# A change to a kernel

A Trainium2 kernel in raw Bass. Each change is traced through the code before it is run; then its result is given, and at the end why.

## The inputs

From the reference program:

~~~python
D_MODEL = 1024
BATCH = 1
SEQ = 256
DEPTH = 1
A_HEADS = 8
A_HEAD_DIM = 64
A_WIDTH = A_HEADS * A_HEAD_DIM
MOBA_BLOCK = 256
MOBA_TOPK = 3
MOBA_Q_CHUNK = 32
REL_BUCKETS = 32
REL_MAX_DIST = 128
B_HEADS = 8
B_HEAD_DIM = 64
B_WIDTH = B_HEADS * B_HEAD_DIM
DECAY_LORA = 64
AAA_LORA = 64
GATE_LORA = 160
GN_EPS = 64e-5
COL_A = 3 * A_WIDTH
COL_B = 3 * B_WIDTH + DECAY_LORA + AAA_LORA + GATE_LORA
COL_G = 2 * D_MODEL
TOTAL_IN = COL_A + COL_B + COL_G
PEER_HEADS = 8
PEER_NKEYS = 128
PEER_EXPERTS = PEER_NKEYS * PEER_NKEYS
PEER_TOPK = 16
PEER_QDIM = 256
PEER_HALF = PEER_QDIM // 2
PEER_CHUNK = 128
RMS_EPS = 1e-6
NEG = -1e30
kernel_name = 'moba_rwkv7_peer_hybrid'
_drawn_inputs = setup_inputs
def setup_inputs(seed: int = 0) -> dict:
    key = jax.random.key(seed)
    ks = jax.random.split(key, 26)
    f32 = jnp.float32
    L = DEPTH
    def nrm(k, shape, scale):
        return jax.random.normal(k, shape, f32) * scale
    ratio = jnp.arange(B_WIDTH, dtype=f32) / (B_WIDTH - 1)
    return {
        'x': nrm(ks[0], (BATCH, SEQ, D_MODEL), 1.0),
        'norm1_g': 1.0 + nrm(ks[1], (L, D_MODEL), 0.02),
        'w_in': nrm(ks[2], (L, D_MODEL, TOTAL_IN), D_MODEL ** -0.5),
        'rwkv_mu': jax.random.uniform(ks[3], (L, COL_B), f32),
        'w0': (-6.5 + 5.0 * ratio ** 0.85)[None, :] + nrm(ks[4], (L, B_WIDTH), 0.1),
        'w_lora_up': nrm(ks[5], (L, DECAY_LORA, B_WIDTH), 0.1),
        'a0': nrm(ks[6], (L, B_WIDTH), 0.1),
        'a_lora_up': nrm(ks[7], (L, AAA_LORA, B_WIDTH), AAA_LORA ** -0.5),
        'g_lora_up': nrm(ks[8], (L, GATE_LORA, B_WIDTH), GATE_LORA ** -0.5),
        'k_k': 0.85 + nrm(ks[9], (L, B_WIDTH), 0.05),
        'k_a': 1.0 + nrm(ks[10], (L, B_WIDTH), 0.05),
        'r_k': nrm(ks[11], (L, B_HEADS, B_HEAD_DIM), 0.1),
        'lnx_g': 1.0 + nrm(ks[12], (L, B_WIDTH), 0.02),
        'lnx_b': nrm(ks[13], (L, B_WIDTH), 0.02),
        'w_proj_a': nrm(ks[14], (L, A_WIDTH, D_MODEL), A_WIDTH ** -0.5),
        'w_proj_b': nrm(ks[15], (L, B_WIDTH, D_MODEL), B_WIDTH ** -0.5),
        'w_out': nrm(ks[16], (L, D_MODEL, D_MODEL), D_MODEL ** -0.5),
        'norm2_g': 1.0 + nrm(ks[17], (L, D_MODEL), 0.02),
        'peer_wq': nrm(ks[18], (L, D_MODEL, PEER_HEADS * PEER_QDIM), D_MODEL ** -0.5),
        'peer_subkeys': nrm(ks[19], (L, PEER_HEADS, 2, PEER_NKEYS, PEER_HALF), PEER_HALF ** -0.5),
        'peer_u': nrm(ks[20], (L, PEER_EXPERTS, D_MODEL), D_MODEL ** -0.5),
        'peer_v': nrm(ks[21], (L, PEER_EXPERTS, D_MODEL), 0.5),
        'rel_bias': nrm(ks[22], (A_HEADS, REL_BUCKETS), 0.5),
        'normf_g': 1.0 + nrm(ks[23], (D_MODEL,), 0.02),
    }
def setup_inputs(seed=0):
    import zlib
    import numpy as np
    out = dict(_drawn_inputs(seed))
    spreads = {}
    factors = {'lnx_g': 2.976, 'lnx_b': 2.873, 'normf_g': 2.902}
    for name, (base, spread) in spreads.items():
        noise = np.random.default_rng([zlib.crc32(name.encode()), seed]).standard_normal(out[name].shape)
        drawn = base * np.exp(spread * noise) if base else spread * noise
        out[name] = jnp.asarray(drawn.astype(out[name].dtype))
    for name, factor in factors.items():
        out[name] = (out[name] * factor).astype(out[name].dtype)
    return out
~~~

## The kernel

This version passes the check below. Parts that the changes do not touch are left out, as marked.

~~~python
import math
from contextlib import ExitStack
import concourse.bass as bass
from concourse import mybir
F32 = mybir.dt.float32
F32R = mybir.dt.float32r
F16 = mybir.dt.float16
U32 = mybir.dt.uint32
ALU = mybir.AluOpType
ACT = mybir.ActivationFunctionType
AX_X = mybir.AxisListType.X
P = 128
# ... lines 13 to 15 left out
KT = D // P
HEADS = 8
HD = 64
W = HEADS * HD
# ... lines 20 to 29 left out
LO_FIRST = 1
WIDE = list(range(18, 26))
PLAIN_UNITS = 6
NKEYS = 128
TOPK = 16
LO_QUERY = 3
# ... lines 36 to 45 left out
GATED_UNITS = NKEYS - FIRST
REPEATS = [P // tokens for tokens in GROUPS]
GATHERS = sum(GROUPS)
COLUMNS = [slice(0, GROUPS[0]), slice(GROUPS[0], GATHERS)]
PICKS_IN = 16 * (2 * sum(REPEATS) - 2)
# ... lines 51 to 63 left out
def block_program(nc, x_t, w_in, w_proj, w_out, w_q, u_t, u_rows, v_t, vecs, gain_row, lora_wa, lora_g, rel_bias_t, bucket_onehot,
                  consts, subkeys_t, out):
    with ExitStack() as ctx:
# ... lines 67 to 115 left out
        bias_dram = nc.dram_tensor("bias_rows", [HEADS, 512], F32, kind="Internal").ap()
# ... lines 117 to 156 left out
        Sb = area(0, 3072, HEADS, 384)
        vtokA = area(5120, 1024, NT, W)
        PT2 = area(7168, 1024, HEADS, P)
        PT01 = hot[:].rearrange("p a b c d -> p (a b c d)").rearrange("p (h k) -> p h k", h=HEADS)
# ... lines 161 to 205 left out
        cand = area(28160, HEADS * PAIRS, HEADS, PAIRS)
        bp = area(28160 + HEADS * PAIRS, P).bitcast(U32)
        bpf = area(28160 + HEADS * PAIRS + P, P)
# ... lines 209 to 238 left out
        lo_dve = sem("lo_made_by_vector")
        lo_pool = sem("lo_made_by_gpsimd")
# ... lines 241 to 294 left out
        staged_made, picks_in = sem("gathered_picks_staged"), sem("picks_and_rows_repeated")
# ... lines 296 to 303 left out
        U_OUT = U_PROJ + KT
        U_Q = U_OUT + KT
        U_U = U_Q + 2 * HEADS
        U_V = U_U + NKEYS
        def unit_bank(g):
            if g in MIX_AT:
                return MIX_AT.index(g) % 3
# ... lines 311 to 313 left out
        def value_slot(j):
            return lo[:, (U_V + j) % 4, :] if j < RAW else lo_pairs[j // 2 - 2][:, j % 2, :]
        def value_raw(j):
            return raw[:, (U_V + j) % 4, :] if j < RAW else raw_pairs[j // 2 - 2][:, j % 2, :]
# ... lines 318 to 325 left out
        def value_landing(j):
            w = (U_V + j) % 4
            return (landed[w], len(range(w, U_V, 4))) if j < RAW else (more_landed[j - RAW], 0)
        block = ctx.enter_context(nc.Block())
        @block.sync
        def _(sp):
# ... lines 332 to 342 left out
            sp.dma_start(con[:, C_M4:NCONST], consts[:, C_M4:NCONST]).then_inc(mask_in, 16)
            for g in range(RAW, U_PROJ):
                sp.wait_ge(unit_done, g - 3)
                load(w_in[g], g % 4)
                if g == BIAS_OUT:
                    sp.wait_ge(rows_sb, 1)
                    sp.dma_start(bias_dram, rowsb[0:HEADS, :]).then_inc(rows_out, 16)
                q = g - BIAS_IN
                if q == 0:
                    sp.wait_ge(rows_out, 16)
                if 0 <= q < 4:
                    h0, qt = 4 * (q // 2), q % 2
                    src = bass.AP(bias_dram.tensor, 512 * h0 + T - P - qt * P, [[1, P], [512, 4], [1, P + P * qt]])
                    sp.dma_start(Sb[:, h0:h0 + 4, P * qt:P * qt + P + P * qt], src).then_inc(bias_in, 16)
            for g in range(U_PROJ, U_OUT):
                sp.wait_ge(unit_done, g - 3)
                load(w_proj[g - U_PROJ], g % 4)
            for g in range(U_OUT, U_Q):
                sp.wait_ge(unit_done, g - 3)
                load(w_out[g - U_OUT], g % 4)
            for g in range(U_Q, U_U):
                sp.wait_ge(unit_done, g - 3)
                load(w_q[g - U_Q], g % 4)
                if g == U_Q + 3:
                    sp.wait_ge(h_made, 8)
                    sp.dma_start(subk, subkeys_t).then_inc(subk_in, 16)
            def load_expert(i, j):
                sp.wait_ge(unit_done, 4 * i + (U_U + j - 3))
                load(u_t[4 * i + j], (U_U + j) % 4)
            copies = [(n, times, q) for n, times in enumerate(REPEATS) for q in range(times)]
            def rows_repeated(n, times, q):
                tokens = GROUPS[n]
                sp.dma_start(repeated[n][tokens * q:tokens * q + tokens], repeated[n][0:tokens]).then_inc(picks_in, 16)
            def picks_spread(n, times, q):
                tokens, at = GROUPS[n], (P - TG, P - GROUPS[1])[n]
                sp.dma_start(picks[tokens * q:tokens * q + tokens, :, COLUMNS[n]],
                             staged[at:at + tokens, :, tokens * q:tokens * q + tokens]).then_inc(picks_in, 16)
            with sp.Fori(0, 2) as i:
                for j in range(RAW):
                    load_expert(i, j)
            sp.wait_ge(xrep_sb, 4)
            for m, copy in enumerate(copies):
                load_expert(2 + m // 4, m % 4)
                if copy[2]:
                    rows_repeated(*copy)
            with sp.Fori(2 + len(copies) // 4, SPREAD_AT) as i:
                for j in range(RAW):
                    load_expert(i, j)
            sp.wait_ge(staged_made, 2)
            sp.wait_ge(picks_ps, 3)
            for m, copy in enumerate(copies):
                load_expert(SPREAD_AT + m // 4, m % 4)
                picks_spread(*copy)
            with sp.Fori(SPREAD_AT + len(copies) // 4, NKEYS // 4) as i:
                for j in range(RAW):
                    load_expert(i, j)
            def load_value(u, j):
                sp.dma_start(value_raw(j), v_t[u]).then_inc(value_landing(j)[0], 16)
            for j in range(RAW):
                sp.wait_ge(unit_done, U_V + j - 3)
                load_value(j, j)
            sp.wait_ge(coef_made, GATED_UNITS + 2)
            for j in range(RAW, 2 * RAW):
                load_value(j, j)
            sp.dma_start(gain_all, gain_row.to_broadcast([P, D])).then_inc(gain_in, 16)
            with sp.Fori(1, NKEYS // 8) as i:
                for j in range(2 * RAW):
                    sp.wait_ge(unit_done, 8 * i + (U_V + j - 7))
                    load_value(8 * i + j, j)
            for tile in range(NT):
                sp.wait_ge(fin_sb, tile + 1)
                sp.dma_start(out_tiles[tile, :, 512:D], result[:, tile, 512:D]).then_inc(stored, 16)
            sp.wait_ge(stored, 64)
        @block.tensor
        def _(pe):
# ... lines 418 to 424 stand in the diff
                pe.wait_ge(lo_sem, lo_count)
            def product(ps, s, mh, ml, k0=0, k1=KT, tile_ready=None):
                for k in range(k0, k1):
                    if tile_ready:
                        tile_ready(k)
                    c = slice(P * k, P * k + P)
                    mm(ps, hi[:, s, c], mh[:, k, :], start=(k == k0), stop=False)
                    mm(ps, hi[:, s, c], ml[:, k, :], start=False, stop=False)
                    last = mm(ps, lo[:, s, c], mh[:, k, :], start=False, stop=(k == k1 - 1))
                return last
            def wide_product(bank, s, both, low_ready, tile_ready=None):
                for k in range(KT):
                    if tile_ready:
                        tile_ready(k)
                    mm(PS[:, bank, :], hi[:, s, P * k:P * k + P], both[:, k].rearrange("p s t -> p (s t)"), start=(k == 0),
                       stop=False, skip_group_check=True)
                pe.wait_ge(lo_pool, low_ready)
                for k in range(KT):
                    last = mm(PS[:, bank, 0:T], lo[:, s, P * k:P * k + P], both[:, k, 0, :], start=False, stop=(k == KT - 1),
                              skip_group_check=True)
                return last
            def spread_rms(bank):
                pe.wait_ge(root_made, 1)
                for t in range(NT):
                    last = mm(PS[:, bank, P * t:P * t + P], rms[:, t:t + 1].to_broadcast([P, P]), ident, start=True,
                              stop=True)
                last.then_inc(rms_ps, 1)
            def low_part_made(n):
                def wait(k):
                    if n == 0:
                        pe.wait_ge(xl_dve, k + 1)
                    elif k < XL_POOL:
                        pe.wait_ge(xl_pool, k + 1)
                    else:
                        pe.wait_ge(xl_dve, KT + k - XL_POOL + 1)
                return wait
            pe.sem_inc(act_evac, 2)
            pe.sem_inc(hot_ps, 2)
            pe.wait_ge(ones_made, 2)
            for _ in range(16):
                mm(PS[:, 3, 0:224], warm[:, 0:P], warm[:, 0:224], start=True, stop=True)
            for q in range(4):
                pe.wait_ge(sq_dve, q + 1)
                for k in (2 * q, 2 * q + 1):
                    last = mm(PS[:, 7, 0:T], ones, sq[:, k, :], start=(k == 0), stop=(k == KT - 1))
            last.then_inc(ss_ps, 1)
            def low_last(g):
                pe.wait_ge(hi_made, g + 1)
                for k in range(KT):
                    c = slice(P * k, P * k + P)
                    if g == 0:
                        pe.wait_ge(uh_made, k + 1)
                        pe.wait_ge(ul_made, k + 1)
                    mm(PS[:, g, 0:T], hi[:, g, c], uh[:, k, :], start=(k == 0), stop=False)
                    mm(PS[:, g, 0:T], hi[:, g, c], ul[:, k, :], start=False, stop=False)
                if g == 0:
                    pe.wait_ge(lo_dve, 1)
                else:
                    pe.wait_ge(lo_pool, g + 1 - LO_FIRST)
                for k in range(KT):
                    last = mm(PS[:, g, 0:T], lo[:, g, P * k:P * k + P], uh[:, k, :], start=False, stop=(k == KT - 1))
                last.then_inc(unit_done, 1)
            low_last(0)
            low_last(1)
            low_last(2)
            def in_unit(g, tile_ready=None):
                pe.wait_ge(hi_made, g + 1)
                if g not in WIDE:
                    pe.wait_ge(lo_pool, g + 1 - LO_FIRST)
                before = [p for p in range(g) if unit_bank(p) == unit_bank(g) and p not in range(26, 30)]
                if before and before[-1] in WIDE:
                    pe.wait_ge(halves_in, WIDE.index(before[-1]) + 1)
                elif before and before[-1] in MIX_AT:
                    pe.wait_ge(mix_made, MIX_AT.index(before[-1]) + 1)
                elif before:
# ... lines 500 to 502 left out
                if g in WIDE:
                    wide_product(unit_bank(g), g % 4, xb, g + 1 - LO_FIRST).then_inc(unit_done, 1)
# ... lines 505 to 575 left out
            def value_unit(g):
                splits_ready(g, lo_pool, g + 1 - LO_FIRST)
# ... lines 578 to 589 left out
            for h in range(HEADS):
# ... lines 591 to 646 left out
            pe.wait_ge(sc_sb, HEADS)
# ... lines 648 to 704 left out
            pe.wait_ge(pt_sb, 2 * HEADS)
# ... lines 706 to 724 left out
            for h in range(HEADS):
# ... lines 726 to 737 left out
            for g in range(U_PROJ, U_OUT):
                k = g - U_PROJ
                splits_ready(g, lo_pool, g + 1 - LO_FIRST)
# ... lines 741 to 746 left out
            for g in range(U_OUT, U_Q):
                k = g - U_OUT
                splits_ready(g, lo_pool, g + 1 - LO_FIRST)
# ... lines 750 to 755 left out
            def query_unit(i, j, tile_ready=None, first=False):
                pe.wait_ge(hi_made, 4 * i + (U_Q + j + 1))
                w, both_out = (U_Q + j) % 4, PS[:, j, :].rearrange("p (s t) -> p s t", s=2)
# ... lines 759 to 762 left out
                if first and j == 0:
                    pe.wait_ge(lo_dve, LO_FIRST + 1)
                elif first:
                    pe.wait_ge(lo_pool, U_Q - LO_FIRST + j)
                else:
                    pe.wait_ge(lo_dve, 4 * i + (U_Q + j + 1 + LO_DVE_Q))
# ... lines 769 to 789 left out
            with pe.Fori(2, 4) as i:
# ... lines 791 to 804 left out
            def expert_unit(i, j, tile_ready=None):
                pe.wait_ge(hi_made, 4 * i + (U_U + j + 1))
                w, o = (U_U + j) % 4, PS[:, U_BANKS[j], :]
# ... lines 808 to 812 left out
                pe.wait_ge(lo_pool, 4 * i + (LO_POOL_IN + j + 1))
# ... lines 814 to 836 left out
            evacs += U_U - U_Q
# ... lines 838 to 843 left out
            with pe.Fori(1, PICKS_AT + 1) as i:
# ... lines 845 to 852 left out
            with pe.Fori(PICKS_AT + 1, FIRST // 4) as i:
# ... lines 854 to 860 left out
            with pe.Fori(FIRST // 4 + 1, NKEYS // 4 - 2) as i:
# ... lines 862 to 864 left out
            for j in range(4):
                pe.wait_ge(coef_made, GATED_UNITS - 8 + j - 3 + 2)
                if GATED_UNITS - 8 + j < SECOND:
                    gated_unit(NKEYS // 4 - 2, j)
                else:
                    expert_unit(NKEYS // 4 - 2, j)
            for j in range(4):
                pe.wait_ge(coef_made, GATED_UNITS - 4 + j - 3 + 2)
                expert_unit(NKEYS // 4 - 1, j)
            def wide_value(j, c, start=False, u=8):
                return mm(PS[:, V_BANKS[c], 0:2 * TD].rearrange("p (s t) -> p s t", s=2),
                          hi[:, (U_V + j) % 4, P * c:P * c + P], coef_slot(u + j)[:, :, 0:TD], start=start, stop=False,
# ... lines 877 to 880 left out
            def value_ready(i, j):
                pe.wait_ge(hi_made, 8 * i + (U_V + j + 1))
                pe.wait_ge(gh_made, 8 * i + (j + 1))
                pe.wait_ge(gl_made, 8 * i + (j + 1))
            def whole_unit(i, j):
# ... lines 886 to 888 left out
                pe.wait_ge(lo_dve, 8 * i + (U_V + j + 1 + LO_DVE_V))
# ... lines 890 to 893 left out
            for c in range(KT - 1):
                if V_BANKS[c] in U_BANKS:
                    pe.wait_ge(coef_made, GATED_UNITS - 1 + U_BANKS.index(V_BANKS[c]))
                wide_value(0, c, start=True, u=0)
            pe.wait_ge(lo_pool, LO_POOL_V + 1)
# ... lines 899 to 906 left out
            pe.wait_ge(lo_pool, LO_POOL_V + 2)
# ... lines 908 to 912 left out
            with pe.Fori(1, NKEYS // 8 - 1) as i:
                for j in range(8):
                    whole_unit(i, j)
            final = NKEYS // 8 - 1
# ... lines 917 to 924 left out
            for c in range(KT):
# ... lines 926 to 929 left out
                if c == 0:
                    pe.wait_ge(lo_dve, 8 * final + (U_V + 7 + 1 + LO_DVE_V))
# ... lines 932 to 944 left out
        def _(act):
# ... lines 946 to 995 left out
            def gate_evac(*gs):
                for g in gs:
                    nc.scalar.activation(gate(GATE_AT.index(g)), finished(g), ACT.Sigmoid).then_inc(act_evac, 1)
            def gate_copy(*gs):
                for g in gs:
                    nc.scalar.copy(gate(GATE_AT.index(g)), finished(g)).then_inc(act_evac, 1)
# ... lines 1002 to 1012 left out
            nc.scalar.copy(rowsb[0:HEADS, :], PS[0:HEADS, 3, :]).then_inc(rows_sb, 1)
# ... lines 1014 to 1160 left out
            for g in range(U_OUT, U_Q):
# ... lines 1162 to 1167 left out
            def query_evac(i, j, cast=True):
                if cast:
                    hi_ahead(U_Q, i, j)
                act.wait_ge(unit_done, 4 * i + (U_Q + j + 1))
                nc.scalar.copy(qT[:, 4 * i + j, :], PS[:, j, T:2 * T]).then_inc(act_evac, 1)
            hi_ahead(U_Q, 0, 0)
# ... lines 1174 to 1182 left out
            with act.Fori(2, 4) as i:
# ... lines 1184 to 1193 left out
            def right_copy(i, j):
                act.wait_ge(unit_done, 4 * i + (U_U + j + 1))
# ... lines 1196 to 1200 left out
            for j in range(4):
                hi_ahead(U_U, 0, j)
# ... lines 1203 to 1210 left out
            with act.Fori(1, PICKS_AT) as i:
                for j in range(4):
                    hi_ahead(U_U, i, j)
                    right_copy(i, j)
                    first_half_gelu(i, j - 2)
            hi_ahead(U_U, PICKS_AT, 0)
            right_copy(PICKS_AT, 0)
            first_half_gelu(PICKS_AT, -2)
            hi_ahead(U_U, PICKS_AT, 1)
# ... lines 1220 to 1224 left out
            for j in (2, 3):
                hi_ahead(U_U, PICKS_AT, j)
                right_copy(PICKS_AT, j)
                first_half_gelu(PICKS_AT, j - 2)
            with act.Fori(PICKS_AT + 1, FIRST // 4) as i:
                for j in range(4):
                    hi_ahead(U_U, i, j)
# ... lines 1232 to 1242 left out
            def value_hi(i, j):
                arrival, before = value_landing(j % 8)
                act.wait_ge(arrival, 16 * (i + j // 8) + 16 * before + 16)
                nc.scalar.copy(hi[:, (U_V + j) % 4, :], value_raw(j % 8)).then_inc(hi_made, 1)
            def second_right_copy(i, j, last=False):
                if last and j >= 2:
                    value_hi(0, j - 2)
                else:
                    hi_ahead(U_U + FIRST, i, j)
                act.wait_ge(unit_done, 4 * i + (U_U + FIRST + j + 1))
# ... lines 1253 to 1265 left out
            with act.Fori(1, final - 2) as i:
# ... lines 1267 to 1276 left out
            def make_gh(i, j):
                act.wait_ge(unit_done, 4 * i + (U_V + j - 3))
# ... lines 1279 to 1290 left out
            act.wait_ge(unit_done, U_V)
# ... lines 1292 to 1296 left out
            with act.Fori(1, 3) as i:
# ... lines 1298 to 1301 left out
            with act.Fori(3, DOTS_DONE) as i:
                for j in range(8):
                    value_ahead(i, j)
            for j in range(4):
                value_ahead(DOTS_DONE, j)
            act.wait_ge(rows_used, LAST_DOT + 1)
            nc.scalar.activation(pick_dot[:, late_dots], pick_dot[:, late_dots], ACT.Gelu).then_inc(dots_gelu, 1)
            for j in range(4, 8):
                value_ahead(DOTS_DONE, j)
            with act.Fori(DOTS_DONE + 1, NKEYS // 8 - 1) as i:
                for j in range(8):
                    value_ahead(i, j)
            for j in range(6):
                value_ahead(NKEYS // 8 - 1, j)
            nc.scalar.preload_act_table(ACT.Sqrt)
            def squares(h, n):
                act.wait_ge(fin_ps, 4 * h + 4)
                b = 2 * h + n
                nc.scalar.activation(sq.rearrange("p a b -> p (a b)")[:, 512 * b:512 * b + 512], PS[:, OUT_AT[h][n], :],
                                     ACT.Square, accum_out=rms[:, b:b + 1]).then_inc(fin_sq, 1)
            def first_columns(n):
                act.wait_ge(fin_inv, n + 1)
                root = rms[:, 2 + n:3 + n]
                nc.scalar.activation(root, root, ACT.Sqrt).then_inc(fin_root, 1)
                act.wait_ge(fin_root, n + 1)
                act.wait_ge(gained, n + 1)
                nc.scalar.activation(result[:, n, 0:512], PS[:, OUT_AT[0][n], :], ACT.Copy, scale=root).then_inc(fin_act, 1)
            for h in range(2):
                for n in range(NT):
                    squares(h, n)
            for n in range(NT):
                first_columns(n)
                act.wait_ge(fin_act, n + 1)
                nc.scalar.dma_start(out_tiles[n, :, 0:512], result[:, n, 0:512]).then_inc(stored, 16)
        @block.gpsimd
        def _(pool):
            def make_lo(base, i, j):
                pool.wait_ge(hi_made, 4 * i + (base + j + 1))
                w = (base + j) % 4
                nc.gpsimd.tensor_tensor(lo[:, w, :], raw[:, w, :], hi[:, w, :].bitcast(F32),
                                        ALU.subtract).then_inc(lo_pool, 1)
            def operand_low():
                for k in range(XL_POOL):
                    pool.wait_ge(xh_made, KT + k + 1)
                    nc.gpsimd.tensor_tensor(xl[:, k, :], xn[:, k, :], xh[:, k, :].bitcast(F32),
                                            ALU.subtract).then_inc(xl_pool, 1)
            pool.wait_ge(lo_dve, 1)
            for g in range(1, 33):
                make_lo(g, 0, 0)
            for lv, size in enumerate(LEVELS):
                for q in range(4):
                    s = 4 * lv + q
                    if lv:
                        pool.wait_ge(x_sb, s - 3)
                    else:
                        pool.wait_ge(xt_dve, 1)
                    old, new = WT[:, pairs(q), :], VT[(lv + 1) % 2][:, pairs(q), :]
                    if size >= HD // 2:
                        pool.wait_ge(kept, columns_kept(s) - (2 if size < HD else 1))
                    if size == HD:
                        nc.gpsimd.tensor_copy(VA[half_rows(1), pairs(q), :], VT[1][half_rows(1), pairs(q), :]).then_inc(kept, 1)
                    elif size == HD // 2:
                        nc.gpsimd.tensor_copy(half_block(new, 0, 1), half_block(old, 0, 1)).then_inc(kept, 1)
                        pool.wait_ge(kept, columns_kept(s) - 1)
                        nc.gpsimd.tensor_copy(half_block(new, 1, 1), half_block(old, 1, 1)).then_inc(kept, 1)
                    else:
                        nc.gpsimd.tensor_copy(crossing(new, size), crossing(old, size)).then_inc(kept, 1)
            pool.wait_ge(kept, columns_kept(STEPS - 1))
            for g in range(33, U_Q):
                make_lo(g, 0, 0)
            for j in range(1, 1 + LO_QUERY):
                make_lo(U_Q, 0, j)
            operand_low()
            def gather(g):
                dots, n = ROW_WORK[g]
                rows = u_rows if dots else v_t.rearrange("n p d -> (n p) d")
# ... lines 1378 to 1389 stand in the diff
                        pool.wait_ge(rows_used, g + 1 - SLOTS)
                    gather(g)
            make_lo(U_V, 0, 0)
            make_lo(U_V, 0, 1)
            for g in range(len(GATHER_AT), 2 * GATHERS):
                pool.wait_ge(rows_used, g + 1 - SLOTS)
                gather(g)
        @block.vector
        def _(dve):
            steps = [0]
            def link(ins):
                steps[0] += 1
                ins.then_inc(dve_step, 1)
                dve.wait_ge(dve_step, steps[0])
            V = nc.vector
            def make_lo(base, i, j):
                w = (base + j) % 4
                dve.wait_ge(hi_made, 4 * i + (base + j + 1))
                V.tensor_tensor(lo[:, w, :], raw[:, w, :], hi[:, w, :].bitcast(F32),
                                ALU.subtract).then_inc(lo_dve, 1)
            def per_channel(a):
                return vec[:, a:a + 1]
            def rms_inverse(dst, src, inv):
                link(V.tensor_scalar(dst, src, 1.0 / D, RMS_EPS, ALU.mult, ALU.add))
                V.reciprocal(dst, dst).then_inc(inv, 1)
            def rms_scale(n, gain, bank, k0=0, k1=KT):
                if n:
                    dve.wait_ge(rms_ps, 1)
                for k in range(k0, k1):
                    V.scalar_tensor_tensor(out=normed(n, k), in0=xT[:, k, :], scalar=per_channel(gain + k),
                                           in1=PS[:, bank, 0:T], op0=ALU.mult, op1=ALU.mult).then_inc(scaled, 1)
            def operand_low(n, k0, k1):
                for k in range(k0, k1):
                    dve.wait_ge(xh_made, KT * n + (k if n else k | 1) + 1)
                    V.tensor_tensor(xl[:, k, :], normed(n, k), xh[:, k, :].bitcast(F32),
                                    ALU.subtract).then_inc(xl_dve, 1)
            V.memset(warm[:].bitcast(F32), 1.0).then_inc(ones_made, 1)
            V.memset(ones, 1.0).then_inc(ones_made, 1)
            V.memset(lg1, 0.0).then_inc(dve_step, 1)
            V.memset(relb[0:64, :], NEG).then_inc(dve_step, 1)
            steps[0] += 2
            V.memset(gn_eps, GN_EPS).then_inc(eps_made, 1)
            V.memset(rms_eps, RMS_EPS).then_inc(eps_made, 1)
            def unit_halves(*gs):
                for g in gs:
                    if g < U_QKV + CT:
                        v, right = query_reversed(qA[:, g - U_QKV, :]), PS[:, unit_bank(g), T:2 * T]
                        right = right.rearrange("p (n t) -> p n t", t=P)
                    else:
                        v, right = kA[:, g - U_QKV - CT, :], PS[:, unit_bank(g), T:2 * T]
                    dve.wait_ge(act_evac, copied(g))
                    V.tensor_tensor(v, right, v, ALU.add).then_inc(halves_in, 1)
            def expert_halves(i, j):
                dve.wait_ge(right_u, 4 * i + (j + 1))
                left = PS[:, U_BANKS[j], 0:TD]
                V.tensor_tensor(left, left, coef[:, 4 * i + j, :], ALU.add).then_inc(halves_u, 1)
            summed, columns_done = [0], [0]
            def ranked(columns):
                columns_done[0] += columns + RANK_FIXED
# ... lines 1449 to 1454 stand in the diff
                x2 = xT[:, 2 * q:2 * q + 2, :]
                V.tensor_tensor(sq[:, 2 * q:2 * q + 2, :], x2, x2, ALU.mult).then_inc(sq_dve, 1)
            def split_low(*ks):
                for k in ks:
                    dve.wait_ge(uh_made, k + 1)
                    V.scalar_tensor_tensor(out=ul[:, k, :], in0=xT[:, k, :], scalar=per_channel(V_N1 + k),
                                           in1=uh[:, k, :].bitcast(F32), op0=ALU.mult, op1=ALU.subtract).then_inc(ul_made, 1)
            square_x(0)
            square_x(1)
            split_low(0, 1)
            square_x(2)
            square_x(3)
            split_low(2, 3, 4, 5, 6, 7)
            make_lo(0, 0, 0)
            dve.wait_ge(x_root, 1)
            V.reciprocal(x_rms, x_root_sb).then_inc(x_rms_made, 1)
            dve.wait_ge(vec_in, 16)
            V.tensor_scalar(vec[:, V_KEEP:V_KEEP + NMIX], vec[:, V_MU:V_MU + NMIX], -1.0, 1.0, ALU.mult,
                            ALU.add).then_inc(keep_made, 1)
            def rescale(g):
                dve.wait_ge(unit_done, g + 1)
                V.tensor_tensor(PS[:, unit_bank(g), 0:T], PS[:, unit_bank(g), 0:T], x_rms, ALU.mult).then_inc(unit_scaled, 1)
            def mix_in(*gs):
                for g in gs:
                    if MIX_AT[g] < PLAIN_UNITS:
                        dve.wait_ge(unit_scaled, g + 1)
                    dve.wait_ge(mix_half, g + 1)
                    V.scalar_tensor_tensor(out=mix[g][:, 1:T], in0=PS[:, unit_bank(MIX_AT[g]), 0:T - 1], scalar=per_channel(V_MU + g),
                                           in1=mix[g][:, 1:T], op0=ALU.mult, op1=ALU.add).then_inc(mix_made, 1)
            dve.wait_ge(x_rms_made, 1)
            rescale(0)
            dve.wait_ge(x_inv_made, 1)
            rms_scale(0, V_N1, 7, 0, 2)
            mix_in(0)
            rms_scale(0, V_N1, 7, 2, 4)
            rescale(1)
            operand_low(0, 0, 2)
            mix_in(1)
            rescale(2)
            rms_scale(0, V_N1, 7, 4, 6)
            operand_low(0, 2, 4)
            mix_in(2)
            dve.wait_ge(xl_dve, 2)
            rms_scale(0, V_N1, 7, 6, 8)
            operand_low(0, 4, 6)
            rescale(3)
            operand_low(0, 6, 8)
            V.memset(Lz[:, :, 0:1], 0.0)
            mix_in(3)
            rescale(4)
            mix_in(4)
            rescale(5)
            dve.wait_ge(lor_sb, 2)
            link(V.memset(scan_ones, 1.0))
            def scan(*cs):
                for c in cs:
                    dve.wait_ge(lor_sb, 4 * (c // 2) + c % 2 + 1)
                    last = V.tensor_tensor_scan(Lz[:, c, 1:T + 1], scan_ones, lw[:, c, :], 0.0, ALU.mult, ALU.add)
                return last
            decay = math.exp(-0.5)
            scan(0, 1)
            link(scan(2, 3))
            mix_in(5, 6)
            link(V.tensor_copy(mids, Lz[:, :, 0:T + 1:HD]))
            V.tensor_tensor(fall_0, mids[:, :, 1:4:2], Lz[:, :, 0:P + 1:P], ALU.subtract)
            V.tensor_scalar(small[:, 32:40].rearrange("p (c n) -> p c n", n=2), mids[:, :, 1:4:2], decay, None, ALU.mult)
            V.tensor_scalar(small[:, 40:48].rearrange("p (c n) -> p c n", n=2), mids[:, :, 1:4:2], -decay, None, ALU.mult)
            V.tensor_tensor(small[:, 52:56].unsqueeze(2), mids[:, :, 1:2], Lz[:, :, HD + P:HD + P + 1], ALU.subtract
                            ).then_inc(mid_made, 1)
            dve.wait_ge(lor_sb, 2 * CT)
            for c in range(CT):
                last = V.tensor_scalar(k2[:, c, :], aB[:, c, :], 1.0, per_channel(V_KA + c), ALU.subtract, ALU.mult)
            link(last)
            roots = PS[:, KK_BANKS[0]:KK_BANKS[1] + 1, :].rearrange("p b (c t) -> p (b c) t", c=2)
            dve.wait_ge(kk_root, 2)
# ... lines 1530 to 1597 left out
            for h in range(HEADS):
# ... lines 1599 to 1601 left out
            dve.wait_ge(sc_sb, HEADS)
# ... lines 1603 to 1706 left out
            for k in range(KT):
# ... lines 1708 to 1713 left out
                if k == 6:
                    make_lo(U_Q, 0, 0)
# ... lines 1716 to 1727 left out
            for j in range(4):
                make_lo(U_Q, 1, j)
# ... lines 1730 to 1733 left out
            with dve.Fori(2, 4) as i:
                for j in range(4):
                    make_lo(U_Q, i, j)
# ... lines 1737 to 1745 left out
            best_ps, sums_ps, scaled_ps = PS[:, 6, T:T + HEADS], PS[:, 6, T + 16:T + 32], PS[:, 6, T:2 * T]
            for n in range(NT):
                def top16(values, vals, idx):
                    N, columns = len(values), P if len(values) > HEADS else PAIRS
# ... lines 1750 to 1779 left out
                for i0, rows, cols, at in PAIR_BLOCKS:
                    shape = [P, HEADS, rows, cols]
# ... lines 1782 to 1786 left out
                top16([cand[:, h, :] for h in range(HEADS)], [bvs[:, n, 16 * h:16 * h + 16] for h in range(HEADS)],
                      [bp[:, 16 * h:16 * h + 16] for h in range(HEADS)])
# ... lines 1789 to 1820 left out
                V.tensor_tensor(b3, b3, best_ps.unsqueeze(2).to_broadcast([P, HEADS, TOPK]),
                                ALU.subtract).then_inc(shift_made, 1)
            for u in range(summed[0], 4 * PICKS_AT):
# ... lines 1824 to 1830 left out
            V.scalar_tensor_tensor(out=staged[tail_tokens, 0, :].bitcast(U32), in0=i2s[tail_tokens, 1, :], scalar=float(NKEYS),
# ... lines 1832 to 1883 left out
            dve.sem_inc(gates_used, 2)
# ... lines 1885 to 1888 left out
            fours = range(FIRST, NKEYS, 4)
# ... lines 1890 to 1911 left out
                if n + 2 < SECOND:
                    one_hots(i, j + 2)
                if early_dot is not None:
                    dot(early_dot)
                second_halves(i, j)
                gated(i, j - 1, min(4, SECOND + 3 - n))
            final = GATED_UNITS // 4 - 1
            for n in range(4, 4 * final):
                if n == (EARLY_STEPS + [4 * final - 1])[0]:
                    dve.wait_ge(picks_in, PICKS_IN)
                gated_step(n // 4, n % 4, EARLY_STEPS.index(n) if n in EARLY_STEPS else None)
            def make_gl_pair(i, j):
                dve.wait_ge(gh_made, 4 * i + (j + 2))
                V.tensor_tensor(xb[:, j:j + 2, 1, 0:TD], coef[:, bass.ds(4 * i + j, 2), :], xb[:, j:j + 2, 0, 0:TD].bitcast(F32),
                                ALU.subtract).then_inc(gl_made, 2)
            def row_added(g):
                n = ROW_WORK[g][1]
                sums = row_sums[0 if n < GROUPS[0] else 1]
                dve.wait_ge(rows_in[g % SLOTS], 16 * (g // SLOTS) + 16)
                if n in (0, GROUPS[0]):
                    V.tensor_scalar(sums, rows_at[g % SLOTS], pick_coef[:, n:n + 1], None, ALU.mult).then_inc(rows_used, 1)
                    return
                dve.wait_ge(rows_used, g)
                V.scalar_tensor_tensor(out=sums, in0=rows_at[g % SLOTS], scalar=pick_coef[:, n:n + 1], in1=sums, op0=ALU.mult,
                                       op1=ALU.add).then_inc(rows_used, 1)
            def pick_coefs(n):
                dve.wait_ge(dots_gelu, 2 - n)
                part = COLUMNS[n]
                link(V.tensor_tensor(pick_coef[:, part], pick_dot[:, part], pick_gate[:, part], ALU.mult))
            def value_operands(i, q):
                make_gl_pair(2 * i + q // 2, q % 2 * 2)
                dve.wait_ge(hi_made, 8 * i + (U_V + 2 * q + 2))
                V.tensor_tensor(value_pair(q, lo, lo_pairs), value_pair(q, raw, raw_pairs), value_pair(q % 2, hi, None).bitcast(F32),
                                ALU.subtract).then_inc(lo_dve, 2)
            for j in range(4):
                second_halves(final, j)
                gated(final, j - 1, SECOND + 3 - 4 * final - j)
                if j == 1:
                    for u in range(2):
                        dve.wait_ge(gh_made, u + 1)
                        V.tensor_tensor(coef_slot(u)[:, 1, 0:TD], coef[:, u, :], coef_slot(u)[:, 0, 0:TD].bitcast(F32),
                                        ALU.subtract).then_inc(gl_made, 1)
            gated(final, 3, SECOND - 4 * final - 1)
            dve.wait_ge(coef_made, GATED_UNITS + 2)
            g = len(EARLY_STEPS)
            for q in range(1, NKEYS // 2):
                value_operands(q // 4, q % 4)
                while g < min(2 * GATHERS, ROWS_AFTER[q]):
                    if ROW_WORK[g][0]:
                        dot(g)
                    else:
                        if ROW_WORK[g][1] in (0, GROUPS[0]):
                            pick_coefs(0 if ROW_WORK[g][1] == 0 else 1)
                        row_added(g)
                    g += 1
            for c in range(KT):
                dve.wait_ge(acc_done, c + 1)
                both = PS[:, V_BANKS[c], :]
                link(V.tensor_tensor(xT[:, c, :], both[:, TD:TD + T], xT[:, c, :], ALU.add))
                V.tensor_tensor(xT[:, c, 0:TD], both[:, 0:TD], xT[:, c, 0:TD], ALU.add).then_inc(tail_made, 1)
            dve.wait_ge(gain_in, 16)
            dve.wait_ge(fin_sq, 2)
            for n in range(NT):
                first_half = PS[:, OUT_AT[0][n], :]
                V.tensor_tensor(first_half, first_half, gain_all[:, 0:512], ALU.mult).then_inc(gained, 1)
            link(V.tensor_scalar(rms[:, 0:2], rms[:, 0:2], D * RMS_EPS, None, ALU.add))
            def mean_inverse(n):
                total = rms[:, 2 + n:3 + n]
                dve.wait_ge(fin_sq, 3 + n)
                link(V.tensor_scalar(total, total, rms[:, n:n + 1], 1.0 / D, ALU.add, ALU.mult))
                V.reciprocal(total, total).then_inc(fin_inv, 1)
            for n in range(NT):
                mean_inverse(n)
            for n in range(NT):
                dve.wait_ge(fin_root, n + 1)
# ... lines 1987 to 1995 stand in the diff
ROWS_AFTER = [EARLY + (len(ROW_WORK) - EARLY) * q // (NKEYS // 2 - 3) for q in range(NKEYS // 2)]
LAST_DOT = GATHERS - 1
DOTS_DONE = (next(q for q in range(NKEYS // 2) if ROWS_AFTER[q] > LAST_DOT) + 2) // 4
XL_POOL = 5
RANK_FIXED, RANK_PER_UNIT = 190, 2110
KK_BANKS = [6, 7]
S_BANKS = [6, 7, 4, 5]
U_BANKS = [0, 1, 4, 5]
V_BANKS = [6, 7, 2, 3, 0, 1, 4, 5]
OUT_AT = [(6, 7), (2, 3)]
PROJ_BANKS = [6, 7, 0, 1]
OUT_BANKS = [2, 3, 4, 5]
REL_ROW = 2
BIAS_OUT, BIAS_IN = 9, 12
MAT_ORDER = [8 * n + 4 * h + c for n in range(2) for c in range(4) for h in range(2)]
def chunk_head(m):
    return m // 8, HD * (m % 8 // 4), m % 4
def shape_constants(np):
    r = np.arange(P)
    c = np.zeros((P, NCONST), np.float32)
    c[:, C_ID:C_ID + P] = np.eye(P)
    c[:, C_CEN:C_CEN + P] = np.eye(P) - (r[:, None] // HD == r[None, :] // HD) / HD
    c[:, C_BLK:C_BLK + P] = r[:, None] // HD == r[None, :] // HD
    c[:, C_IOTA:C_IOTA + P] = r[None, :]
    strict, incl = r[None, :] > r[:, None], r[None, :] >= r[:, None]
    for n, m in enumerate((strict, incl, strict[:, ::-1], incl[:, ::-1], strict.T, incl.T)):
        c[:, C_M4 + P * n:C_M4 + P * n + P] = m
    def lower_left(n):
        t, s = r[:, None], r[None, :]
        return (t // (2 * n) == s // (2 * n)) & (t // n % 2 == 1) & (s // n % 2 == 0)
    low, even = lower_left(1), (r // 2 % 2 == 0)[None, :]
    def diagonal(full):
        return np.concatenate([full[0:HD, 0:HD], full[HD:P, HD:P]], axis=0)
    unit = np.eye(P)
    c[:, C_NM1:C_NM1 + HD] = diagonal(unit - 1.0 * ((low.T & even) | (low & ~even)))
    c[:, C_NM1 + HD:C_NM1 + 2 * HD] = diagonal(unit - 1.0 * ((low.T & ~even) | (low & even)))
    c[:, C_NM1 + 2 * HD:C_NM1 + 3 * HD] = diagonal(unit)
    c[:, C_NM1 + 3 * HD:C_NM1 + 4 * HD] = diagonal(lower_left(HD // 2) | lower_left(HD // 2).T)
    for k, n in enumerate(LEVELS[:-2]):
        c[:, C_LV + HD * k:C_LV + HD * k + HD] = diagonal(lower_left(n) | lower_left(n).T)
    hot = np.zeros((33, 512), np.float32)
    for m in range(512):
        n = T - 1 - m
        if n < 0:
            b = 32
        elif n < 16:
            b = n
        else:
            f = np.float32(np.log(np.float32(n) / np.float32(16))) / np.float32(math.log(128 / 16))
            b = min(16 + int(np.float32(f) * np.float32(16)), 31)
        hot[b, m] = 1
    return c, hot
def kernel(**inputs):
    import numpy as _np
    import concourse.bacc as _bacc
    from concourse import mybir as _mybir
    from concourse.bass_utils import run_bass_kernel_spmd as _run
    i = {k: _np.asarray(v) for k, v in inputs.items()}
    def units(w):
        n = w.shape[1] // P
        return _np.ascontiguousarray(w.reshape(KT, P, n, P).transpose(2, 1, 0, 3)).reshape(n, P, D)
    def cols(a):
        return a.reshape(-1, P).T
    w = i['w_in'][0]
    o = 3 * W
    lora = slice(o + 3 * W, o + 3 * W + 2 * LORA)
    n_in = 2 * o + 2 * LORA + GLORA
    spare = _np.zeros((D, 2 * P - GLORA), w.dtype)
    w_all = _np.concatenate([w[:, lora], w[:, o + W:o + 2 * W], w[:, lora.stop:n_in], spare, w[:, o:o + W],
                             w[:, o + 2 * W:o + 3 * W], w[:, 0:o], w[:, n_in + 3 * P:]], axis=1)
    early = [w[:, n_in + P * k:n_in + P * k + P] for k in range(3)]
    w_all = _np.concatenate([w_all[:, 0:10 * P], early[0], w_all[:, 10 * P:11 * P], early[1], w_all[:, 11 * P:12 * P],
                             early[2], w_all[:, 12 * P:]], axis=1)
    m = i['rwkv_mu'][0]
    mu = _np.concatenate([m[3 * W:3 * W + 2 * LORA], m[W:2 * W], m[3 * W + 2 * LORA:], spare[0], m[0:W], m[2 * W:3 * W]])
# ... lines 2071 to 2076 left out
    arrays = {
# ... lines 2078 to 2082 left out
        'u_units': i['peer_u'][0].reshape(NKEYS, NKEYS, KT, P).transpose(1, 3, 2, 0).reshape(NKEYS, P, D),
        'u_rows': i['peer_u'][0].reshape(NKEYS, NKEYS, D).transpose(1, 0, 2).reshape(NKEYS * NKEYS, D),
        'v_units': i['peer_v'][0].reshape(NKEYS, NKEYS, D).transpose(1, 0, 2),
# ... lines 2086 to 2092 left out
        'subkeys_t': i['peer_subkeys'][0].reshape(2 * HEADS, NKEYS, P).transpose(2, 0, 1),
# ... lines 2094 to 2104 left out
~~~

## The check

Each version is built for the chip and then run in the instruction-level simulator with its race detector on. The run must end, and the outputs must be finite and agree with the reference within bounds. A version can fail by a data race, a semaphore race, a deadlock, NaN or inf, wrong values, a read of memory that it has not written, or a refusal by the build. The simulator fills memory that was never written with NaN and refuses most reads of bytes that still belong to an earlier tile. The race detector takes semaphore waits and drains, with what follows from them, as order. Queue order serves between TensorE's matmuls and transposes, except in the row-tile case below; on another engine it does not order a compute instruction's write after an earlier compute instruction's read, whatever the distance. It also counts as data races, when nothing orders them, two engines on one PSUM bank and 32-partition quadrant, reads included; two matmuls from different row tiles of one tiling mode into one bank and quadrant; and two Pool instructions in which different Q7 cores both read or both write the same 16 partitions, the cores being counted from each operand's start partition. A wait on an engine's compute instruction covers its earlier compute instructions. Most reads of SBUF or PSUM bytes last written under another tensor's name are refused, padding included.

## Change 1, to the kernel above

~~~diff
--- before.py
+++ after.py
@@ -418,7 +418,7 @@
             mm = nc.tensor.matmul
             LO_POOL_IN = U_Q - LO_FIRST + LO_QUERY
             LO_DVE_Q = LO_FIRST - LO_QUERY - U_Q
-            LO_DVE_V = LO_FIRST + 2 * HEADS - LO_QUERY - (U_V + 2)
+            LO_DVE_V = LO_FIRST + 2 * HEADS - LO_QUERY + len(LO_BY_VECTOR) - (U_V + 2)
             LO_POOL_V = LO_POOL_IN + NKEYS
             def splits_ready(g, lo_sem, lo_count):
                 pe.wait_ge(hi_made, g + 1)
@@ -1378,12 +1378,14 @@
                 nc.gpsimd.indirect_dma_start(
                     out=rows_at[g % SLOTS], out_offset=None, in_=rows,
                     in_offset=bass.IndirectOffsetOnAxis(ap=pick_row[:, n:n + 1], axis=0)).then_inc(rows_in[g % SLOTS], 16)
-            with pool.Fori(0, GATHER_AT[0] // 4) as i:
-                for j in range(4):
-                    make_lo(U_U, i, j)
-            pool.wait_ge(picks_in, PICKS_IN)
-            for u in range(GATHER_AT[0] // 4 * 4, NKEYS):
-                make_lo(U_U, u // 4, u % 4)
+            for u in range(NKEYS):
+                if u in LO_BY_VECTOR:
+                    pool.wait_ge(lo_dve, LO_FIRST + 2 * HEADS - LO_QUERY + LO_BY_VECTOR.index(u) + 1)
+                    pool.sem_inc(lo_pool, 1)
+                else:
+                    make_lo(U_U, u // 4, u % 4)
+                if u == GATHER_AT[0]:
+                    pool.wait_ge(picks_in, PICKS_IN)
                 if u in GATHER_AT:
                     g = GATHER_AT.index(u)
                     if g >= SLOTS:
@@ -1449,6 +1451,8 @@
                 if columns_done[0] >= RANK_PER_UNIT and summed[0] < 4 * PICKS_AT:
                     columns_done[0] -= RANK_PER_UNIT
                     expert_halves(summed[0] // 4, summed[0] % 4)
+                    if summed[0] + 2 in LO_BY_VECTOR:
+                        make_lo(U_U, (summed[0] + 2) // 4, (summed[0] + 2) % 4)
                     summed[0] += 1
             def square_x(q):
                 dve.wait_ge(x_in[q], 16)
@@ -1987,9 +1991,10 @@
                 V.scalar_tensor_tensor(out=result[:, n, 512:D], in0=PS[:, OUT_AT[1][n], :], scalar=rms[:, 2 + n:3 + n],
                                        in1=gain_all[:, 512:D], op0=ALU.mult, op1=ALU.mult).then_inc(fin_sb, 1)
 SPREAD_AT = 16
+LO_BY_VECTOR = [12, 28, 44]
 SLOTS, ROW_BLOCKS = 5, [0, 1, 2, 3, 5]
-EARLY_STEPS = []
-GATHER_AT = [104, 107, 110, 113, 116]
+EARLY_STEPS = [14, 19, 24, 29, 34, 39]
+GATHER_AT = [79, 84, 89, 94, 99, 104, 110, 112, 114, 116, 118]
 ROW_WORK = [(True, GROUPS[0] + n) for n in range(GROUPS[1])] + [(True, n) for n in range(GROUPS[0])]
 ROW_WORK += [(False, GROUPS[0] + n) for n in range(GROUPS[1])] + [(False, n) for n in range(GROUPS[0])]
 EARLY = len(EARLY_STEPS)
~~~

### Trace

1. Hunks in order.
 - `LO_DVE_V` gains `len(LO_BY_VECTOR)`, which moves PE's `lo_dve` thresholds for value units.
 - The Pool loop over 104 units plus its tail becomes one unrolled loop over 128 units. Units in `LO_BY_VECTOR` become a wait on `lo_dve` and `pool.sem_inc(lo_pool, 1)`, and the `picks_in` wait moves.
 - `ranked` gains a Vector `make_lo` of unit `summed[0] + 2`, touching `raw`, `hi`, `lo` and `lo_dve`.
 - The constants are `LO_BY_VECTOR = [12, 28, 44]`, six `EARLY_STEPS` and eleven `GATHER_AT`. They touch `rows_at`, `rows_in`, `rows_used` and `picks_in`.

2. Count of `lo_dve`. Before the expert units Vector makes lo for unit 0 (1), query unit 0 (1), query units 4 to 7 (4) and 8 to 15 (8), which is 14. The formula `LO_FIRST + 2 * HEADS - LO_QUERY` gives 1 + 16 - 3 = 14. Pool therefore waits for 15, 16 and 17 at units 12, 28 and 44, each reached only by the matching Vector subtraction. After these the count is 17. `value_operands` starts at q = 1 and adds 2 for value units 2 and 3, so value unit v needs 17 + v - 1 = v + 16. PE waits `8 * i + (U_V + j + 1 + LO_DVE_V)` = v + 1 + 17 - 2 = v + 16. The last trip uses the same constant. The query threshold, `LO_DVE_Q`, lies before the new increments and stays right.

3. Count of `lo_pool`. PE waits `4 * i + (LO_POOL_IN + j + 1)`, one per expert unit. Every trip of the new loop adds one, by `make_lo` or by `sem_inc`, so the total is still `LO_POOL_IN + NKEYS` and `LO_POOL_V` holds.

4. Are the bytes of unit 12 safe on Vector? The slot is `(U_U + 12) % 4`, last used by unit 8. SP reloads `raw` after `unit_done` reaches U_U + 9, so unit 8 has been multiplied. ACT waits for that load and makes hi, and Vector waits `hi_made` for U_U + 13. The write of `lo` thus follows PE's reads of unit 8, which themselves followed Pool's write. The next load, unit 16, waits for unit 12 done. PE finishes that only after `lo_pool`, which Pool raised after `lo_dve`. Pool's `make_lo` of unit 16 waits for `hi_made` behind that load. Every neighbour is fenced, and the operands are SBUF fp32 on Vector, starting in the same partitions.

5. Can unit 12 deadlock? The call stands after `expert_halves(10)`, which waits `right_u` 11. For that PE has finished unit 10, and Pool can supply lo up to 11 without a new wait. The last stage of ACT replaces `hi_ahead` of j by `value_hi(0, j - 2)` for j of 2 and 3, so `hi_ahead` runs two units ahead. hi of 12 is then made before `right_copy` of 10. Vector's `hi_made` wait is already met. Units 28 and 44 follow with 26 and 42 summed.

6. Does `ranked` reach 42? If `range(summed[0], 4 * PICKS_AT)` starts at 42 or below, that tail would sum unit 42 in lines not shown. The calls of `ranked`, `PAIRS` and `PICKS_AT` are left out, so this cannot be formed. The threshold is 2110 and each call adds 190 plus its columns; two passes over 16 lists of 128 columns and 8 lists of `PAIRS` give a total of that order if each operation is counted. No printed line shows a miss.

7. Is `pool.sem_inc` ordered behind the preceding `make_lo`? Unit 11's subtraction raises `lo_pool` at completion, then the increment for 12 follows a `lo_dve` wait. Vector's lo of 12 needs unit 10 done but not Pool's lo of 11. The Trainium skill's PSUM page warns that a sequencer-only increment may fire while an earlier engine instruction is in flight. On such reading the increment for 12 could meet PE's wait for 11. The check, however, says a wait on an engine's compute instruction covers its earlier compute instructions. Whether this builder's `sem_inc` counts as such an instruction is not printed. Elsewhere `dve.sem_inc(gates_used, 2)` is used mid-stream, but its companions are left out and close nothing. This stays a real risk.

8. Gathers. The wait on `PICKS_IN` is written at `u == GATHER_AT[0]`, after `make_lo` of 79 and before gather 0, so `pick_row` keeps its fence. SP issues the spreads beginning with load 64, one per load. The group sizes are left out, so the end cannot be stated. Loads follow `unit_done`, and Pool has supplied lo for all of 0 to 79 before it blocks. SP can thus go on past 79 if PE does.

9. Vector now waits for `picks_in` at step 14. By then gated indices up to 12 have been issued. PE waits for coef_made index - 3 + 2 in the printed form, and `GATED_UNITS + 2` as the full count suggests an offset of two, so PE can reach about index 16. Gather 0 needs hi of 79, made at ACT step 77, after unit 76. This works where FIRST + 16 is at least 76. `FIRST` is left out; step 39 inside `range(4, 4 * final)` needs `FIRST` at most 84. A value near 68 satisfies both.

10. Slots. Gather 5 at unit 104 waits `rows_used` 1 (step 14), gather 6 at 110 waits 2 (step 19), 7 at 112 waits 3, 8 at 114 waits 4, 9 at 116 waits 5, and 10 at 118 waits 6 (step 39). With FIRST near 68, step 39 is unit 107, which needs no lo past 118. Dot 5 at step 39 needs gather 5 at 104, which needs only dot 0. No cycle appears. After the loop Pool resumes at `len(GATHER_AT)` = 11, and Vector at `len(EARLY_STEPS)` = 6, so no row is skipped or doubled.

11. Is `rows_at` free at unit 79 rather than 104? Its area is left out, as is the scratch of `dot`. `picks_in` follows `staged_made` on Vector, so ranking scratch is finished. The other tenants cannot be judged. `ROWS_AFTER` and `DOTS_DONE` are computed from `EARLY`, so ACT's `rows_used` wait of `LAST_DOT + 1` follows.

12. Weighing. The counters agree at both ends, and the new Vector lo is closed by `dve.wait_ge(hi_made, ...)`. The riskiest new access is PE's read of lo for unit 12, closed by Pool's wait on `lo_dve` before its increment. The foremost remaining danger is a semaphore race from the bare `sem_inc`; next come the unseen tenants of `rows_at` and the reach of `ranked`. The forecast is a pass.

Verdict before the run: it passes the check (chance of passing: 66 in 100).

### Result

The version failed with a semaphore race.

~~~text
SemaphoreRace: Pool (I-6452) increments semaphore 110:lo_made_by_gpsimd from 73 to 74 and is not ordered after PE (I-3289)'s wait for it >= 73, which can be met by Pool (I-6450) (incremented it to 73) and also by this update: on hardware the wait may pass after either.
~~~

## Trying a fix

Step 7 found this: I-6450 is Pool's `make_lo` of unit 11, raising `lo_pool` to 73; I-6452 is unit 12's bare `sem_inc`, unordered behind its completion. Units 28 and 44 share the line. Pool must first wait for its own count, `U_Q - LO_FIRST + LO_QUERY + u`.

~~~diff
--- before.py
+++ after.py
@@ -1382,4 +1382,5 @@
                 if u in LO_BY_VECTOR:
                     pool.wait_ge(lo_dve, LO_FIRST + 2 * HEADS - LO_QUERY + LO_BY_VECTOR.index(u) + 1)
+                    pool.wait_ge(lo_pool, U_Q - LO_FIRST + LO_QUERY + u)
                     pool.sem_inc(lo_pool, 1)
                 else:
~~~

Before expert unit u Pool has raised `lo_pool` U_Q - 1 + 3 + u times, which is 73 at unit 12 and matches the message. The wait puts each bare increment after all those that PE's wait counted, and Pool's own earlier work meets it, so it adds no cycle. What remains is hidden: the tenants of `rows_at`, the reach of `ranked`, and the `picks_in` wait after unit 79, which could block if the spreads run past load 82. Chance of passing: 74 in 100.

The patched version passed the check.

The pass confirms that the new wait orders the three bare increments; the patched version was not run on a chip. It cures the fault and keeps the whole change. It gives up only the overlap of Pool's sequencer with the subtraction still in flight. The forecast's "past load 82" is one short: load 83 waits for `U_U + 80`, which unit 79 supplies, so Pool's `picks_in` wait could block the spreads only past load 83.

## Why change 1 failed

An increment that a wait did not count is safe when it is ordered after that wait or after the increments counted; the bare one had neither order. Before the change each expert unit's increment rode on its own `make_lo` subtraction in Pool's FIFO.

The Trainium skill's PSUM page says that the sequencer waits only for dispatch of earlier instructions. A chip could therefore give PE stale low parts; that was not run.

The trace in hindsight. Step 7 reached the place and the hazard but left it undecided by leaning on "A wait on an engine's compute instruction covers its earlier compute instructions". That rule concerns waits on an engine's compute instruction; a bare increment following an unfinished subtraction is no such wait. Step 7 itself noted that Vector's work on unit 12 does not need Pool's lo of unit 11, so the `lo_dve` wait could not close the gap. The printed loop already showed the race.

Step 3 checked only totals: one increment per unit is right as a count and silent about which instruction supplies each value. Step 12 then named PE's read of lo for unit 12 as the riskiest access and, although it called the `sem_inc` race the foremost remaining danger, still forecast a pass. The exposed read is that of unit 11. Step 10 rests on `FIRST` near 68, a value that fits the bounds of step 9 but that no printed line gives.

To carry over. Where a bare `sem_inc` replaces an increment attached to a compute instruction on a counted semaphore, check that it is ordered after the increments that an earlier wait counted, or after that wait. A wait by the issuing engine for the semaphore's previous value gives the first order; a wait on another engine's work gives one only if that work itself follows those increments or that wait.
